# A change to a kernel

A Trainium2 kernel in Tile. Each change is traced through the code before it is run; then its result is given, and at the end why.

## The reference

~~~python
import jax, jax.numpy as jnp
from jax import lax
import numpy as np
D_MODEL = 1024
BATCH = 1
SEQ = 1024
DEPTH = 2
DEC_BATCH = 1
DEC_SEQ = 32
PAST_LEN = 256
CHUNK = 64
N_MIXERS = 2
N_SGU_LAYERS = (DEPTH + 1) // 2
N_POOL_LAYERS = DEPTH // 2
D_SGU = 2 * D_MODEL
SGU_GROUPS = 8
SGU_GROUP_DIM = D_SGU // SGU_GROUPS
SGU_LEN = 128
POOL_WINDOWS = (2, 4, 8, 16)
POOL_GROUPS = len(POOL_WINDOWS)
POOL_GROUP_DIM = D_MODEL // POOL_GROUPS
POOL_MAX_W = max(POOL_WINDOWS)
POOL_STATE = POOL_MAX_W - 1
D_FF = 4 * D_MODEL
N_MOD = 6
EPS = 1e-6
kernel_name = "hybrid_sgu_pool_stream_encoder_step"
def rmsnorm(x, g):
    xf = x.astype(jnp.float32)
    y = xf * lax.rsqrt(jnp.mean(xf * xf, axis=-1, keepdims=True) + EPS)
    return (y * g.astype(jnp.float32)).astype(x.dtype)
def sgu_chunk_mask():
    pos = jnp.arange(SGU_LEN)
    return (pos[None, :] // CHUNK) <= (pos[:, None] // CHUNK)
def sgu_mixer(h, w_in, g_v, w_s, b_s, w_out, T):
    bsz, L, _ = h.shape
    z = jax.nn.gelu(h @ w_in)
    u, v = jnp.split(z, 2, axis=-1)
    v = rmsnorm(v, g_v)
    vr = v.reshape(bsz, L // T, T, SGU_GROUPS, SGU_GROUP_DIM)
    w = w_s[:, :T, :T] * sgu_chunk_mask()[:T, :T].astype(w_s.dtype)
    s = jnp.einsum('gij,bnjgd->bnigd', w, vr)
    s = s + jnp.transpose(b_s[:, :T])[None, None, :, :, None]
    s = s.reshape(bsz, L, D_SGU)
    return (u * s) @ w_out, v
def pool_mixer(h_ext, n_out, w_grp, scale):
    bsz, L, _ = h_ext.shape
    hf = h_ext.astype(jnp.float32)
    csum = jnp.pad(jnp.cumsum(hf, axis=1), ((0, 0), (POOL_MAX_W, 0), (0, 0)))
    rows = jnp.arange(L - n_out, L)
    start = POOL_MAX_W + L - n_out
    outs = []
    for g, w in enumerate(POOL_WINDOWS):
        sl = slice(g * POOL_GROUP_DIM, (g + 1) * POOL_GROUP_DIM)
        win = csum[:, start:start + n_out, sl] - csum[:, start - w:start - w + n_out, sl]
        cnt = jnp.minimum(w, rows + 1).astype(jnp.float32)[None, :, None]
        outs.append(win / cnt)
    pooled = jnp.concatenate(outs, axis=-1) - hf[:, L - n_out:]
    pooled = pooled.astype(h_ext.dtype).reshape(bsz, n_out, POOL_GROUPS, POOL_GROUP_DIM)
    y = jnp.einsum('btgc,gcd->btgd', pooled, w_grp).reshape(bsz, n_out, D_MODEL)
    return y * scale
def trunk(x, c, pool_cache, g_norm, w_ada, b_ada, sgu_w_in, sgu_g_v, sgu_w_s, sgu_b_s,
          sgu_w_out, pool_w_grp, pool_scale, ffn_w_up, ffn_w_down):
    sample = pool_cache is not None
    L = x.shape[1]
    sgu_states, pool_states = [], []
    for i in range(DEPTH):
        mod = jax.nn.silu(c) @ w_ada[i] + b_ada[i]
        sh1, sc1, gt1, sh2, sc2, gt2 = jnp.split(mod[:, None, :], N_MOD, axis=-1)
        h = rmsnorm(x, g_norm[i, 0]) * (1 + sc1) + sh1
        j = i // N_MIXERS
        if i % N_MIXERS == 0:
            T = L if sample else SGU_LEN
            mix, v = sgu_mixer(h, sgu_w_in[j], sgu_g_v[j], sgu_w_s[j], sgu_b_s[j], sgu_w_out[j], T)
            if sample:
                sgu_states.append(v)
        else:
            h_ext = jnp.concatenate([pool_cache[j].astype(h.dtype), h], axis=1) if sample else h
            mix = pool_mixer(h_ext, L, pool_w_grp[j], pool_scale[j])
            pool_states.append(h_ext[:, h_ext.shape[1] - POOL_STATE:])
        x = x + gt1 * rmsnorm(mix, g_norm[i, 1])
        h = rmsnorm(x, g_norm[i, 2]) * (1 + sc2) + sh2
        f = jnp.square(jax.nn.relu(h @ ffn_w_up[i])) @ ffn_w_down[i]
        x = x + gt2 * rmsnorm(f, g_norm[i, 3])
    return x, sgu_states, pool_states
def setup_inputs(seed: int = 0) -> dict:
    key = jax.random.key(seed)
    ks = jax.random.split(key, 20)
    f32 = jnp.float32
    nrm = lambda k, shape, s=1.0: (jax.random.normal(k, shape, f32) * s)
    return {
        "x_prompt": nrm(ks[0], (BATCH, SEQ, D_MODEL)),
        "x_sample": nrm(ks[1], (DEC_BATCH, DEC_SEQ, D_MODEL)),
        "cache_pool": nrm(ks[2], (N_POOL_LAYERS, DEC_BATCH, POOL_STATE, D_MODEL)),
        "c_prompt": nrm(ks[3], (BATCH, D_MODEL)),
        "c_sample": nrm(ks[4], (DEC_BATCH, D_MODEL)),
        "g_norm": 1.0 + nrm(ks[5], (DEPTH, 4, D_MODEL), 0.05),
        "w_ada": nrm(ks[6], (DEPTH, D_MODEL, N_MOD * D_MODEL), 0.5 * D_MODEL ** -0.5),
        "b_ada": nrm(ks[7], (DEPTH, N_MOD * D_MODEL), 0.02),
        "sgu_w_in": nrm(ks[8], (N_SGU_LAYERS, D_MODEL, 2 * D_SGU), D_MODEL ** -0.5),
        "sgu_g_v": 1.0 + nrm(ks[9], (N_SGU_LAYERS, D_SGU), 0.05),
        "sgu_w_s": nrm(ks[10], (N_SGU_LAYERS, SGU_GROUPS, SGU_LEN, SGU_LEN), SGU_LEN ** -0.5),
        "sgu_b_s": 1.0 + nrm(ks[11], (N_SGU_LAYERS, SGU_GROUPS, SGU_LEN), 0.1),
        "sgu_w_out": nrm(ks[12], (N_SGU_LAYERS, D_SGU, D_MODEL), D_SGU ** -0.5),
        "pool_w_grp": nrm(ks[13], (N_POOL_LAYERS, POOL_GROUPS, POOL_GROUP_DIM, POOL_GROUP_DIM), POOL_GROUP_DIM ** -0.5),
        "pool_scale": 1.0 + nrm(ks[14], (N_POOL_LAYERS, D_MODEL), 0.1),
        "ffn_w_up": nrm(ks[15], (DEPTH, D_MODEL, D_FF), D_MODEL ** -0.5),
        "ffn_w_down": nrm(ks[16], (DEPTH, D_FF, D_MODEL), D_FF ** -0.5),
    }
def reference(x_prompt, x_sample, cache_pool, c_prompt, c_sample, g_norm, w_ada, b_ada,
              sgu_w_in, sgu_g_v, sgu_w_s, sgu_b_s, sgu_w_out, pool_w_grp, pool_scale,
              ffn_w_up, ffn_w_down):
    y_prompt, _, pool_p = trunk(x_prompt, c_prompt, None, g_norm, w_ada, b_ada, sgu_w_in,
                                sgu_g_v, sgu_w_s, sgu_b_s, sgu_w_out, pool_w_grp, pool_scale,
                                ffn_w_up, ffn_w_down)
    y_sample, sgu_s, pool_s = trunk(x_sample, c_sample, cache_pool, g_norm, w_ada, b_ada, sgu_w_in,
                                    sgu_g_v, sgu_w_s, sgu_b_s, sgu_w_out, pool_w_grp, pool_scale,
                                    ffn_w_up, ffn_w_down)
    state_pool_prompt = jnp.stack(pool_p, axis=0)
    state_sgu_sample = jnp.stack(sgu_s, axis=0)
    state_pool_sample = jnp.stack(pool_s, axis=0)
    return (y_prompt, y_sample, state_pool_prompt, state_sgu_sample, state_pool_sample)
_drawn_inputs = setup_inputs
def setup_inputs(seed=0):
    import zlib
    import numpy as np
    out = dict(_drawn_inputs(seed))
    spreads = {}
    factors = {}
    for name, (base, spread) in spreads.items():
        noise = np.random.default_rng([zlib.crc32(name.encode()), seed]).standard_normal(out[name].shape)
        drawn = base * np.exp(spread * noise) if base else spread * noise
        out[name] = __import__('jax').numpy.asarray(drawn.astype(out[name].dtype))
    for name, factor in factors.items():
        out[name] = (out[name] * factor).astype(out[name].dtype)
    return out
~~~

## The kernel

This version passes the check below. Parts that the changes do not touch are left out, as marked.

~~~python
from collections import deque
from contextlib import ExitStack
import concourse.bass as bass
import concourse.tile as tile
from concourse import mybir
from concourse.masks import make_identity
from concourse._compat import with_exitstack
F32 = mybir.dt.float32
F32R = mybir.dt.float32r
AF = mybir.ActivationFunctionType
ALU = mybir.AluOpType
AX = mybir.AxisListType
P = 128
D = 1024
KB = D // P
SEQ = 1024
DEC = 32
SGU = 2048
FF = 4096
EPS = 1e-6
HALO = 16
NV = 2
TILES = [(0, 384, 0), (384, 384, 0), (768, 256, DEC)]
NT = len(TILES)
W_SLOTS = 16
RAW_SLOTS = 3
WINDOWS = (2, 4, 8, 16)
# ... lines 28 to 53 left out
):
    nc = tc.nc
    act = nc.scalar.activation
    mm = nc.tensor.matmul
    time = {"pe": 0.0, "dve": 0.0}
    def tick(us):
        time["pe"] += us
        time["dve"] = max(time["dve"], time["pe"] - 4.0)
    def on_dve(op, fixed, rate):
        def run(out, *args, **kw):
            n = 1
            for k in out.shape[1:]:
                n *= k
            time["dve"] += fixed + n / rate
            return op(out, *args, **kw)
        return run
    tt = on_dve(nc.vector.tensor_tensor, 0.16, 930.0)
    stt = on_dve(nc.vector.scalar_tensor_tensor, 0.16, 840.0)
    ts = on_dve(nc.vector.tensor_scalar, 0.1, 930.0)
    def pool(name, **kw):
        return ctx.enter_context(tc.tile_pool(name=name, bufs=1, reuse_waits="tile", **kw))
# ... lines 75 to 78 left out
    dram = pool("dram", space=bass.MemoryType.DRAM)
    ncol = [p + s for _, p, s in TILES]
    segs = [
        [(0, p, 0)] + ([(p, s, 1)] if s else []) for _, p, s in TILES
    ]
    hh = [None] * NT
    hl = [None] * NT
    rows = [
        [(g_norm.rearrange("l f (k p) -> (l f k) p", p=P), 64)],
        [(b_ada.rearrange("l (k p) -> (l k) p", p=P), 96)],
        [
            (c_prompt.rearrange("o (k p) -> (o k) p", p=P), 8),
            (c_sample.rearrange("o (k p) -> (o k) p", p=P), 8),
            (pool_scale.rearrange("o (k p) -> (o k) p", p=P), 8),
            (sgu_g_v.rearrange("o (k p) -> (o k) p", p=P), 16),
        ],
    ]
    vecs = [
        (const if i == 1 else small).tile([P, sum(k for _, k in parts)], F32, name=f"vec{i}")
        for i, parts in enumerate(rows)
    ]
    acc = [const.tile([P, KB, HALO + n], F32, name=f"acc{t}") for t, n in enumerate(ncol)]
    xd = [dram.tile([P, KB, n], F32, name=f"xd{t}") for t, n in enumerate(ncol)]
    vd = dram.tile([SEQ + DEC, SGU], F32, name="vd")
    LAST = [(0, 0, P), (P, 0, P), (ncol[-1] - P, P - DEC, DEC)]
    xsd = dram.tile([DEC, KB, P // DEC, ncol[-1]], F32, name="xsd")
    ident = const.tile([P, P], F32, name="ident")
    make_identity(nc, ident)
    onesr = const.tile([P, P], F32R, name="ones")
    one = work.tile([P, 384], F32, tag="c", bufs=3, name="one")
    nc.vector.memset(one[:, :P], 1.0)
    nc.vector.tensor_copy(onesr, one[:, :P])
    ones = onesr.bitcast(F32)
    squares = small.tile([P, DEC], F32, name="squares")
    nc.vector.tensor_tensor(
        out=squares, in0=ident[:, 0:DEC], in1=ident[:, DEC : 2 * DEC], op=ALU.add
    )
    for i in (2, 3):
        nc.vector.tensor_tensor(
            out=squares, in0=squares, in1=ident[:, i * DEC : (i + 1) * DEC], op=ALU.add
        )
    inv = small.tile([P, 16], F32, name="inv")
    epsT = small.tile([P, 1], F32, name="eps")
    nc.vector.memset(epsT, EPS * D / P)
    for i in range(16):
        nc.vector.memset(inv[:, i : i + 1], 1.0 / (i + 1))
    def A(t, kb, c0=0, w=None):
        w = ncol[t] - c0 if w is None else w
        return acc[t][:, kb, HALO + c0 : HALO + c0 + w]
    def room(part, t, name, dtype=F32):
        return work.tile([P, KB, ncol[t]], dtype, tag=f"h{part}{t}", bufs=1, name=name)
    def ps_up(name):
        return psum.tile([P, 512], F32, tag="pu", bufs=2, name=name)
    def ps_dn(name):
        return psum.tile([P, 512], F32, tag="pd", bufs=3, name=name)
    def ps_ms(name):
        return psum.tile([P, 512], F32, tag="pm", bufs=3, name=name)
    def t_m(name):
        return work.tile([P, 384], F32, tag="m", bufs=3, name=name)
    def t_c(name):
        return work.tile([P, 384], F32, tag="c", bufs=3, name=name)
    def t_st(name):
        return small.tile([P, 4], F32, tag="st", bufs=6, name=name)
    def t_x(name, shape):
        return small.tile(shape, F32, tag="x3", bufs=3, name=name)
    def t_raw(name):
        return work.tile([P, 1024], F32, tag="raw", bufs=RAW_SLOTS, name=name)
    vec_rows = [t_m(f"row{i}") for i in range(3)]
    def load_vectors(i, part):
        at = sum(k for _, k in rows[i][: part.start])
        for ap, k in rows[i][part]:
            nc.scalar.dma_start(vec_rows[i][at : at + k, :P], ap)
            at += k
    csil = small.tile([P, KB, NV], F32, name="csil")
    csil32 = work.tile([P, NV, 256], F32, tag="aa", bufs=2, name="csil32").rearrange(
        "p v (k m) -> p (v k) m", m=32
    )[:, 0:KB, :]
    def turn_conditions():
        raw = vec_rows[2]
        nc.vector.memset(csil32, 0.0)
        act(out=raw[0:16, P : 2 * P], in_=raw[0:16, :P], func=AF.Silu)
        act(out=raw[0:16, 2 * P : 2 * P + 1], in_=epsT[0:16, :], func=AF.Sqrt)
        pt = ps_ms("csilT")
        nc.tensor.transpose(pt[:, 0:16], raw[0:16, P : 2 * P], ident[0:16, 0:16])
        nc.vector.tensor_copy(csil, pt[:, 0:16].rearrange("p (v k) -> p k v", v=NV))
        nc.vector.tensor_copy(csil32[:, :, 0:NV], csil)
    def turn_vectors():
        for raw, v in zip(vec_rows, vecs):
            n = v.shape[1]
            pt = ps_ms("rowT")
            nc.tensor.transpose(pt[:, :n], raw[:n, :P], ident[:n, :n])
            nc.vector.tensor_copy(v, pt[:, :n])
    gT = vecs[0]
# ... lines 172 to 174 left out
    def g_of(l, f):
        return gT[:, (l * 4 + f) * 8 : (l * 4 + f) * 8 + 8]
    ssx = small.tile([P, 9], F32, name="ssx")
    nc.vector.memset(ssx, 1.0)
    shift = small.tile([P, 2, 2, KB, NV], F32, name="shift")
    coef = small.tile([P, 2, 4, NV, KB], F32, name="coef")
    stream = []
    witem = {}
    def add_w(key, ap, shape):
        stream.append(("w", key, ap, shape))
# ... lines 185 to 211 left out
    def add_x(b):
        if b < 8:
            ap = x_prompt[0, b * P : (b + 1) * P, :]
        else:
            ap = x_sample[0]
        stream.append(("x", b, ap, None))
    def v_item(p, q):
        return (
            ("v", p, q),
            sgu_w_in[0][q * 256 : (q + 1) * 256, SGU + p * 512 : SGU + (p + 1) * 512].rearrange(
                "(k p) f -> p k f", p=P
            ),
            (2, 512),
        )
    def w_vpiece(p):
        for q in range(4):
            add_w(*v_item(p, q))
    def w_groups(n):
        gs, _ = mixes[n]
# ... lines 231 to 248 left out
        l, c, _ = passes[n]
# ... lines 250 to 273 left out
    def some_ada(n):
        for _ in range(min(n, len(rest))):
            add, l, j = rest.pop(0)
            add(l, j)
# ... lines 278 to 316 left out
    def in_raw(k):
        kind, key = stream[k][:2]
        return kind != "x" and not (kind == "ada" and k < first_ada)
# ... lines 320 to 326 left out
    def issue():
        while state["issued"] < len(stream):
# ... lines 329 to 337 left out
            else:
                r = work.tile([P, 1024], F32, tag="W", bufs=W_SLOTS, name=f"raw{k}")
# ... lines 340 to 349 left out
    def do_w(key, r):
        wh = work.tile([P, 1024], F32R, tag="W", bufs=W_SLOTS, name="wh_" + "_".join(map(str, key)))
        wl = work.tile([P, 1024], F32R, tag="W", bufs=W_SLOTS, name="wl_" + "_".join(map(str, key)))
        act(out=wh, in_=r, func=AF.Copy)
        witem[key] = (wh, wl)
        if key == ("v", 0, 0):
            late_lo.append(lambda: tt(out=wl, in0=r, in1=wh.bitcast(F32), op=ALU.subtract))
        else:
            tt(out=wl, in0=r, in1=wh.bitcast(F32), op=ALU.subtract)
# ... lines 359 to 411 left out
        def fold():
            x = s[:, :256].rearrange("p (h a j) -> p a h j", h=2, a=4)
            pb = gather(f"adat{l}_{sl}", [x[:, a, :, 0:NV] for a in range(4)])
            ada_finish(
                l, sl // 4, 2 * (sl % 4), pb[:, : 2 * NV].rearrange("p (k v) -> p k v", v=NV)
            )
        pe_folds.append(fold)
    def do_ada(l, sl, q, r, w):
        nq = w // 128
        if q == 0:
            aas = [
                work.tile([P, 512], F32, tag="aa", bufs=2, name=f"aa{l}_{sl}_{w}_{i}")
# ... lines 424 to 441 left out
        if i == 0:
            ada_acc["sums"] = small.tile([P, NV, DEC], F32, tag="sums", bufs=2, name=f"sums{l}_{which}")
        sums = ada_acc["sums"]
# ... lines 445 to 447 left out
        nb = w // DEC
# ... lines 449 to 458 left out
        def fold():
            state["folds"] -= 1
            x = sums.rearrange("p v (k a) -> p a v k", a=4)
            pa = gather(f"ada{l}_{which}", [x[:, a] for a in range(4)])
            ada_finish(l, which, 0, pa[:, : NV * KB].rearrange("p (v k) -> p k v", v=NV))
        defer(fold, fold_lag[0])
    fold_lag = [3.0]
    def defer(step, us=None):
        at = 0.0 if us is None else max(time["pe"], time["dve"]) + us
        deferred.append((at, step))
    def run_deferred(force=False):
        n = len(deferred)
        while n > 0 and (force or deferred[0][0] <= time["pe"]):
            deferred.pop(0)[1]()
            n -= 1
    def x_squares(b, r):
        nr = P if b < 8 else DEC
        act(
            out=junk[:nr, :, :P],
            in_=r[:nr],
            func=AF.Square,
            accum_out=ssx[:nr, b : b + 1],
        )
    def x_turn(b, r):
        t = min(b // 3, 2)
        c0 = (b - 3 * t) * P
        nr = P if b < 8 else DEC
        for half in range(2):
# ... lines 487 to 499 left out
    def do_x(b, r):
        x_squares(b, r)
        if b < 3:
            x_turn(b, r)
        else:
            x_turns.append(lambda: x_turn(b, r))
    def stream_ready():
        k = state["next"]
        if k >= len(stream):
            return False
        if stream[k][0] == "w":
            i = wpos[stream[k][1]] - W_SLOTS // 2
            return i < 0 or worder[i] in wdone
        return True
# ... lines 514 to 534 left out
    def folds_hold(kind, key):
        if kind not in ("ada", "wide"):
            return False
        ns = 4 if kind == "ada" else 2
        return key[2] == 0 and key[1] % ns == 0 and state["folds"] > 1
    def stream_waits():
        kind, key = stream[state["next"]][:2]
        if kind == "w":
            return bool(fillers) and wpos[key] > state["used"] + 5 and time["dve"] > time["pe"] + 1.0
        if folds_hold(kind, key):
            return True
        return kind in ("ada", "wide") and time["dve"] > time["pe"] + 0.5
    def need_w(key):
        state["used"] = max(state["used"], wpos[key])
        while key not in witem:
            assert stream_ready(), key
            stream_step()
        return witem[key]
    def need_ada(l, which):
        k = max(ada_last[(l, which * 4 + i)] for i in range(4))
        while state["next"] <= k:
            assert stream_ready()
            stream_step()
        run_deferred(True)
        run_deferred(True)
    def w_finish(key):
        wdone.add(key)
# ... lines 562 to 565 left out
        def open_(f):
            return force or gates.get(f[0], 0.0) <= time["pe"]
# ... lines 568 to 586 left out
    def weave(streams=1):
        if streams:
            n = 0
            run_deferred()
            while n < streams and stream_ready() and not stream_waits():
                stream_step()
                n += 1
        while time["dve"] < time["pe"] and fillers:
            if not pull():
                break
    def finish(tag):
        while any(f[0] == tag for f in fillers):
            pull(True)
    def spread(t, ss, tag, out, dg):
        npr, nsm = TILES[t][1], TILES[t][2]
        blk = [(c * P, P) for c in range(npr // P)] + ([(npr, nsm)] if nsm else [])
        nb = len(blk)
        ms, r0, q = t_st(f"ms_{tag}"), t_st(f"r0_{tag}"), t_st(f"q_{tag}")
# ... lines 605 to 608 left out
        stt(out=q[:, :nb], in0=q[:, :nb], scalar=-0.5, in1=ms[:, :nb], op0=ALU.mult, op1=ALU.mult)
        stt(out=r0[:, :nb], in0=q[:, :nb], scalar=1.5, in1=r0[:, :nb], op0=ALU.add, op1=ALU.mult)
        yield False
        pb = ps_ms(f"pb_{tag}")
        for b, (c0, w) in enumerate(blk):
            act(out=dg[:w, c0 : c0 + w], in_=ident[:w, :w], func=AF.Copy, scale=r0[:w, b : b + 1])
        for b, (c0, w) in enumerate(blk):
# ... lines 616 to 618 left out
    class Stat:
        def __init__(self, t, tag, split=True):
            self.t, self.tag, self.n, self.split = t, tag, ncol[t], split
        def square(self, k, src=None):
# ... lines 623 to 650 left out
            if k + w == KB and self.split:
                self.parts = [
                    work.tile([P, 384], F32R, tag=g, bufs=3, name=f"s{g}_{self.tag}") for g in "cm"
# ... lines 654 to 664 left out
        def finish(self, out):
# ... lines 666 to 672 left out
            r = work.tile([P, 384], F32, tag="rr", bufs=2, name=f"r_{self.tag}")[:, :n]
# ... lines 674 to 679 left out
            yield False
    def residual(st, l, cf, tag, out, store=True, stat=True):
        t = st.t
        n = ncol[t]
        xos = {}
        def load(k2):
            xos[k2] = t_x(f"xo_{tag}_{k2}", [P, 2, n])
            nc.sync.dma_start(xos[k2], xd[t][:, 2 * k2 : 2 * k2 + 2, :])
# ... lines 688 to 691 left out
        for half in range(2):
# ... lines 693 to 714 left out
        out.append(st2)
    def modulate(st, l, cf, sh, keep=False):
        t = st.t
        got = []
        yield from st.finish(got)
        yield from apply(t, l, cf, sh, got[0])
    def apply(t, l, cf, sh, r, keep=False):
        hh[t] = room("h", t, f"hh{l}_{cf}_{t}", F32R)
        hl[t] = room("l", t, f"hl{l}_{cf}_{t}", F32R)
# ... lines 724 to 726 left out
        for part in parts:
# ... lines 728 to 753 left out
    def first_norm(t):
        n = ncol[t]
        nb = 3
        cp = t_c(f"r_h0_{t}")
        got = []
        yield from spread(t, ssx[:, 3 * t : 3 * t + nb], f"h0_{t}", got, cp)
        act(out=cp[:, :n], in_=got[0][:, :n], func=AF.Copy)
        yield "statistics"
        yield from apply(t, 0, 0, 0, cp, keep=True)
    def products(ps, n, terms):
        last = len(terms) - 1
        tick(3 * len(terms) * (0.004 + n / 2265.0))
        for i, (wh, wl, rh, rl) in enumerate(terms):
            mm(ps[:, :n], wh, rh, start=i == 0, stop=False)
            mm(ps[:, :n], wh, rl, start=False, stop=False)
            mm(ps[:, :n], wl, rh, start=False, stop=i == last)
    ssqv = small.tile([P, 9, 4], F32, name="ssqv")
# ... lines 771 to 793 left out
    def v_end(ps, p, b):
        m = P if b < 8 else DEC
        vt = t_x(f"vt{p}_{b}", [P, 512])
        z = ps
        if b == 8:
            act(out=vt[:m, :], in_=ps[m : 2 * m, :], func=AF.Copy)
            tt(out=vt[:m, :], in0=vt[:m, :], in1=ps[:m, :], op=ALU.add)
            z = vt
        act(out=vt[:m, :], in_=z[:m, :], func=AF.Gelu_apprx_tanh)
        act(out=ps[:m, :], in_=vt[:m, :], func=AF.Square, accum_out=ssqv[:m, b, p : p + 1])
        nc.sync.dma_start(vd[b * P : b * P + m, p * 512 : (p + 1) * 512], vt[:m, :])
    def statistics(h):
        while next(h) != "statistics":
            pass
    def stream_to(kind, key):
        k = max(i for i, s in enumerate(stream) if s[0] == kind and s[1] == key)
        while state["next"] <= k:
            stream_step()
        run_deferred()
# ... lines 813 to 832 left out
    def early_end(bs):
        for b in bs:
            v_end(early_ps[b], 0, b)
    def conditions(q):
        stream_to("ada", (0, 4 + q, 1))
        stream_to("ada", (0, q, 1))
        pe_folds.pop(0)()
# ... lines 840 to 882 left out
        ps = ps_ms("pv0_5")
# ... lines 884 to 894 left out
        for _ in h2:
            pass
    hs = []
    for half in range(2):
        x = work.tile([P, 384], F32R, tag="rr", bufs=2, name=f"hs{half}")[:, : 8 * DEC].rearrange(
# ... lines 900 to 905 left out
    rv = small.tile([P, 9], F32, name="rv")
    rms = small.tile([P, 9, 2], F32, name="rms")
    def v_rms(t):
        c = slice(3 * t, 3 * t + 3)
        x, m, q = rv[:, c], rms[:, c, 0], rms[:, c, 1]
        nc.vector.tensor_reduce(out=x, in_=ssqv[:, c, :], op=ALU.add, axis=AX.X)
        ts(m, x, 1.0 / SGU, EPS, op0=ALU.mult, op1=ALU.add)
        act(out=x, in_=m, func=AF.Sqrt)
        nc.vector.reciprocal(out=x, in_=x)
        tt(out=q, in0=x, in1=x, op=ALU.mult)
        stt(out=q, in0=q, scalar=-0.5, in1=m, op0=ALU.mult, op1=ALU.mult)
        stt(out=x, in0=q, scalar=1.5, in1=x, op0=ALU.add, op1=ALU.mult)
# ... lines 918 to 921 left out
        ps = ps_dn(f"pv{p}_{b}")
# ... lines 923 to 951 left out
    def flush():
        while pending:
            pending.pop(0)()
    def t_hid(kind, name):
        return work.tile([P, 384], F32R, tag="h" + kind, bufs=5, name=name)
    def split(dst_hi, dst_lo, src, n):
        act(out=dst_hi[:, :n], in_=src[:, :n], func=AF.Copy)
        tt(out=dst_lo[:, :n], in0=src[:, :n], in1=dst_hi[:, :n].bitcast(F32), op=ALU.subtract)
    def accumulate(t, d, ps, first):
        n = ncol[t]
        if first:
            act(out=A(t, d), in_=ps[:, :n], func=AF.Copy)
        else:
            tt(out=A(t, d), in0=A(t, d), in1=ps[:, :n], op=ALU.add)
    def up_terms(wkey, t):
        wh, wl = need_w(wkey)
        return [
            (wh[:, k * P : (k + 1) * P], wl[:, k * P : (k + 1) * P], hh[t][:, k, :], hl[t][:, k, :])
            for k in range(KB)
        ]
    sgu_stack = ExitStack()
    sgu = sgu_stack.enter_context(tc.tile_pool(name="sgu", bufs=1, reuse_waits="tile"))
    def sgu_group(g):
        wt = sgu.tile([P, P], F32, tag="wt", bufs=2, name=f"wt{g}")
        nc.sync.dma_start(wt, sgu_w_s[0, g])
        bb = sgu.tile([P, P], F32, tag="bs", bufs=2, name=f"bs{g}")
        nc.scalar.dma_start(bb, sgu_b_s[0, g].partition_broadcast(P))
        def turn():
            pt = ps_ms(f"wsT{g}")
            nc.tensor.transpose(pt[:, :P], wt, ident)
            nc.vector.tensor_copy(wt, pt[:, :P])
            nc.vector.memset(wt[64:P, 0:64], 0.0)
        return wt, bb, [turn]
    def sgu_item(p, t, mix, after):
        gs, tiles = mixes[p]
        last = t == tiles[-1]
        n = ncol[t]
        col0, npr, nsm = TILES[t]
# ... lines 990 to 992 left out
        def inputs(g):
            vl = vls[g] = t_x(f"vl{g}_{t}", [P, 3, 256])
            nc.sync.dma_start(
                vl[:, :nch, :],
                vd[col0 : col0 + npr, g * 256 : (g + 1) * 256].rearrange("(c p) d -> p c d", p=P),
            )
            if nsm:
                nc.gpsimd.memset(vl[:, nch, :], 0.0)
                nc.sync.dma_start(
                    vl[:nsm, nch, :], vd[SEQ : SEQ + nsm, g * 256 : (g + 1) * 256]
                )
        def factors(g):
            wt, _, turn = mix[g]
            while turn:
                turn.pop()()
            wr = wrs[g] = t_m(f"wr{g}_{t}")
            for c in range(nch):
                b = col0 // P + c
                ts(wr[:, c * P : (c + 1) * P], wt, rv[:, b : b + 1], None, op0=ALU.mult)
            if nsm:
                nc.vector.memset(wr[:, npr : npr + nsm], 0.0)
                ts(wr[:nsm, npr : npr + nsm], wt[:nsm, :nsm], rv[:nsm, 8:9], None, op0=ALU.mult)
        us = []
        def up(g, k):
            if k == 0:
                inputs(g)
            ps = ps_up(f"pu{g}_{t}_{k}")
            products(ps, n, up_terms(("u", p, g, k), t))
            if k == 0:
                factors(g)
            if last:
                w_finish(("u", p, g, k))
            u = t_m(f"u{g}_{t}_{k}")
            act(out=u[:, :n], in_=ps[:, :n], func=AF.Gelu_apprx_tanh)
            us.append(u)
        def gate(g):
# ... lines 1029 to 1050 left out
            for k, sp in enumerate(sps):
                f = 2 * g + k
                s = t_c(f"s{g}_{t}_{k}")
                stt(
                    out=s[:, :npr].rearrange("p (c j) -> p c j", j=P),
                    in0=sp[:, :npr].rearrange("p (c j) -> p c j", j=P),
                    scalar=gvT[:, f : f + 1],
                    in1=bb.unsqueeze(1).broadcast_to([P, nch, P]),
# ... lines 1059 to 1061 left out
                if nsm:
                    stt(
                        out=s[:, npr : npr + nsm],
                        in0=sp[:, npr : npr + nsm],
                        scalar=gvT[:, f : f + 1],
                        in1=bb[:, :nsm],
# ... lines 1068 to 1074 left out
        def down():
            for d in range(KB):
                ps = ps_dn(f"po{gs[0]}_{t}_{d}")
                terms = []
                for j, (a, b) in enumerate(hid):
                    wh, wl = need_w(("o", p, gs[j // 2], d // 4))
                    o = (j % 2) * 512 + (d % 4) * P
                    terms.append((wh[:, o : o + P], wl[:, o : o + P], a[:, :n], b[:, :n]))
                products(ps, n, terms)
                accumulate(t, d, ps, gs[0] == 0)
                if d == 0 and after is not None:
                    st = Stat(t, f"rs_{t}")
                if after is not None:
                    st.square(d)
                if last and d % 4 == 3:
                    for g in gs:
                        w_finish(("o", p, g, d // 4))
                weave(d % 2)
            if after is not None:
                after(st)
        for j in range(4):
            up(gs[j // 2], j % 2)
# ... lines 1097 to 1102 left out
    def ffn_item(p, t, after):
        l, c, tiles = passes[p]
        last = t == tiles[-1]
        n = ncol[t]
        hid = []
        def up(j):
            ps = ps_up(f"pf{l}_{c}_{t}_{j}")
            products(ps, n, up_terms(("up", p, j), t))
            if last:
                w_finish(("up", p, j))
            r = t_m(f"r{l}_{c}_{t}_{j}")
            act(out=r[:, :n], in_=ps[:, :n], func=AF.Relu)
            a, b = t_hid("h", f"fh{l}_{c}_{t}_{j}"), t_hid("l", f"fl{l}_{c}_{t}_{j}")
            act(out=r[:, :n], in_=r[:, :n], func=AF.Square)
            split(a, b, r, n)
            hid.append((a, b))
        def down():
            for d in range(KB):
                ps = ps_dn(f"pg{l}_{c}_{t}_{d}")
                wh, wl = need_w(("dn", p, d // 2))
                terms = []
                for j in range(4):
                    o = j * 256 + (d % 2) * P
                    a, b = hid[j]
                    terms.append((wh[:, o : o + P], wl[:, o : o + P], a[:, :n], b[:, :n]))
                products(ps, n, terms)
                accumulate(t, d, ps, c == 0)
                if d == 0 and after is not None:
                    st = Stat(t, f"rf{l}_{t}", l == 0 or t < NT - 1)
                if after is not None:
                    st.square(d)
                    if l == 1 and t == NT - 1:
                        scale_last(d)
                        if d in (2, 4, 6):
                            turn_last(d - 2)
                            turn_last(d - 1)
                if last and d % 2 == 1:
                    w_finish(("dn", p, d // 2))
                weave(d % 2)
            if after is not None:
                after(st)
        for j in range(4):
            up(j)
            weave()
            if j == 0:
                flush()
        pending.append(down)
    last_ps = {}
    def scale_last(d):
        t = NT - 1
        if d == 0:
            last_ps["x"], last_ps["raw"] = (
                room(part, 0, f"xlast_{part}").rearrange("p k n -> p (k n)").rearrange(
                    "p (b d) -> p b d", d=D
                )
                for part in "hl"
            )
            src = xsd.rearrange("c k q n -> c (k q) n")
            for i, (c0, r0, nr) in enumerate(LAST):
                for r1 in range(r0, r0 + nr, DEC):
                    nc.sync.dma_start(
                        last_ps["raw"][r1 : r1 + DEC, i, :].rearrange("p (m n) -> p m n", n=DEC),
                        src[:, :, c0 + r1 : c0 + r1 + DEC],
                    )
        if d in (3, 4, 5):
            i, r0, nr = d - 3, LAST[d - 3][1], LAST[d - 3][2]
            nc.vector.transpose(
                out=last_ps["x"][r0 : r0 + nr, i, :], in_=last_ps["raw"][r0 : r0 + nr, i, :]
            )
        for c0, w, v in segs[t]:
            a = A(t, d, c0, w)
            act(out=a, in_=a, func=AF.Copy, scale=coef[:, 1, 3, v, d : d + 1])
    def turn_last(d):
        half = d // 4
        for i, (c0, _, _) in enumerate(LAST):
            if d % 4 == 0:
                take = ps_up if half == 0 and i < 2 else (ps_ms if half == 0 or i < 2 else ps_dn)
                last_ps[(i, half)] = take(f"yT{i}_{half}")
            nc.tensor.transpose(
                last_ps[(i, half)][:, (d % 4) * P : (d % 4 + 1) * P], A(NT - 1, d, c0, P), ident
            )
    def mix_to_ffn(st, l):
        t = st.t
        out = []
        need_ada(l, 2)
        yield from residual(st, l, 1, f"r1_{l}_{t}", out)
        if l == 1 and t == NT - 1:
            for q in range(P // DEC):
                nc.sync.dma_start(xsd[:, :, q, :], acc[t][DEC * q : DEC * (q + 1), :, HALO:])
        need_ada(l, 4)
        yield from modulate(out[0], l, 2, 3)
    def to_ffn0(st):
        fillers.append((f"ffn0_{st.t}", mix_to_ffn(st, 0)))
    for p, (gs, tiles) in enumerate(mixes):
        mix = {g: sgu_group(g) for g in gs}
        for t in tiles:
            sgu_item(p, t, mix, to_ffn0 if gs[-1] == 7 else None)
    sgu_stack.close()
    late = pool("late")
    pool_ext = {}
    def to_pool(st):
        t = st.t
        n = ncol[t]
        npr, nsm = TILES[t][1], TILES[t][2]
        def run():
            need_ada(0, 5)
            out = []
            yield from residual(st, 0, 3, f"r2_0_{t}", out)
            need_ada(1, 1)
            got = []
            yield from out[0].finish(got)
            r = got[0]
            if nsm:
                ext = t_m("ext")
                pool_ext["e"] = ext.rearrange("p (k c) -> p k c", k=KB)
                for half in range(2):
                    cr = t_x(f"cache{half}", [P, 512])
                    nc.sync.dma_start(cr[:15, :], cache_pool[0, 0, :, half * 512 : (half + 1) * 512])
                    pt = ps_ms(f"cacheT{half}")
                    for i in range(4):
                        k = half * 4 + i
                        nc.tensor.transpose(
                            pt[:, i * 16 : i * 16 + 15], cr[:15, i * P : (i + 1) * P], ident[:15, :15]
                        )
                    nc.vector.tensor_copy(
                        pool_ext["e"][:, half * 4 : half * 4 + 4, 1:16],
                        pt[:, :64].rearrange("p (a b) -> p a b", a=4)[:, :, 0:15],
                    )
                nc.vector.memset(pool_ext["e"][:, :, 0:1], 0.0)
                yield False
            for k in range(KB):
                for c0, w, v in segs[t]:
                    a = A(t, k, c0, w)
                    stt(
                        out=a,
                        in0=a,
                        scalar=coef[:, 1, 0, v, k : k + 1],
                        in1=r[:, c0 : c0 + w],
                        op0=ALU.mult,
                        op1=ALU.mult,
                    )
                    dst = a if v == 0 else pool_ext["e"][:, k, 16 : 16 + w]
                    act(
                        out=dst,
                        in_=a,
                        func=AF.Identity,
# ... lines 1249 to 1252 left out
            if t == 0:
                nc.vector.memset(acc[0][:, :, 0:HALO], 0.0)
            if t + 1 < NT:
                nc.vector.tensor_copy(acc[t + 1][:, :, 0:HALO], acc[t][:, :, n : n + HALO])
            yield 0.5 if t == NT - 1 else False
# ... lines 1258 to 1276 left out
            for src, w, dst0, nm in parts:
                for g in range(4):
# ... lines 1279 to 1293 left out
                    body = cur[:, :, HALO:]
                    hsrc = src[:, 2 * g : 2 * g + 2, HALO:]
                    dst = acc[t][:, 2 * g : 2 * g + 2, HALO + dst0 : HALO + dst0 + w]
                    win = WINDOWS[g]
                    first = t == 0
                    if first:
# ... lines 1300 to 1305 left out
                        tt(
                            out=dst[:, :, 0:win],
                            in0=cur[:, :, HALO : HALO + win],
                            in1=hsrc[:, :, 0:win],
                            op=ALU.subtract,
                        )
                    o = win if first else 0
                    stt(
                        out=dst[:, :, o:],
                        in0=body[:, :, o:],
                        scalar=1.0 / win,
# ... lines 1317 to 1322 left out
            for g in range(4):
# ... lines 1324 to 1327 left out
                else:
                    wg = late.tile([P, 2, 256], F32, tag="wg", bufs=1, name=f"wg{t}_{g}")
                nc.sync.dma_start(wg, pool_w_grp[0, g].rearrange("(k p) d -> p k d", p=P))
                pss = []
                for e in range(2):
                    ps = ps_dn(f"pp{t}_{g}_{e}")
                    for k in range(2):
                        mm(ps[:, :n], wg[:, k, e * P : (e + 1) * P], A(t, 2 * g + k), start=k == 0, stop=k == 1)
                    pss.append(ps)
                for e in range(2):
# ... lines 1338 to 1341 left out
        fillers.append((f"ffn1_{t}", run()))
    def run_ffn(l, after):
        for p, (pl, c, tiles) in enumerate(passes):
            if pl != l:
                continue
            for t in tiles:
                if c == 0:
                    if any(f[0] == f"ffn{l}_{t}" for f in fillers):
                        flush()
                    finish(f"ffn{l}_{t}")
                ffn_item(p, t, after if c == 7 else None)
    run_ffn(0, to_pool)
    def to_out(st):
        t = st.t
        col0, npr, nsm = TILES[t]
        blocks = [
            (c * P, P, y_prompt[0, col0 + c * P : col0 + (c + 1) * P, :]) for c in range(npr // P)
        ]
        if nsm:
            blocks.append((npr, nsm, y_sample[0]))
        def last():
            turn_last(KB - 2)
            pn = ps_dn("pn_last")
            nb = len(LAST)
            for k in (0, KB - 1):
                if k > 0:
                    turn_last(KB - 1)
                for i, (c0, _, _) in enumerate(LAST):
                    mm(
                        pn[:, 2 * i : 2 * i + 2],
                        st.sq[:, k, c0 : c0 + P],
                        ones[:, 0:2],
                        start=k == 0 and i == 0,
                        stop=k > 0 and i == nb - 1,
                        skip_group_check=True,
                    )
            sums = pn[:, : 2 * nb].rearrange("p (b c) -> p b c", c=2)[:, :, 0]
            r, q = (t_st(f"{x}_last")[:, :nb] for x in ("r", "q"))
            act(out=r, in_=sums, func=AF.Abs_reciprocal_sqrt, scale=1.0 / D)
            tt(out=q, in0=r, in1=r, op=ALU.mult)
            stt(out=q, in0=sums, scalar=-0.5 / D, in1=q, op0=ALU.mult, op1=ALU.mult)
            stt(out=r, in0=q, scalar=1.5, in1=r, op0=ALU.add, op1=ALU.mult)
            xt = last_ps["x"]
            dsts = [dst for _, _, dst in blocks]
            for i, (_, r0, nr) in enumerate(LAST):
                rows = slice(r0, r0 + nr)
                for half in range(2):
                    d = slice(half * 512, half * 512 + 512)
                    stt(
                        out=xt[rows, i, d],
                        in0=last_ps[(i, half)][rows, :],
                        scalar=r[rows, i : i + 1],
                        in1=xt[rows, i, d],
                        op0=ALU.mult,
                        op1=ALU.add,
                    )
                    nc.sync.dma_start(dsts[i][:, d], xt[rows, i, d])
            yield False
        def run():
            need_ada(1, 5)
            if t == NT - 1:
                yield from last()
                return
            yield from residual(st, 1, 3, f"r2_1_{t}", [], store=False, stat=False)
            turned = room("h", t, f"turned{t}")
            dst = y_prompt[0, col0 : col0 + npr, :].rearrange(
                "(b i) (k q c) -> q k i b c", i=DEC, q=P // DEC, c=DEC
            )
            for k in range(KB):
                time["dve"] += 0.1 + npr / 930.0
                nc.vector.transpose(out=turned[:, k, :], in_=A(t, k))
                for q in range(P // DEC):
                    (nc.gpsimd if q == 3 else nc.sync).dma_start(
                        dst[q, k],
                        turned[DEC * q : DEC * (q + 1), k, :].rearrange("p (b c) -> p b c", c=DEC),
                    )
                yield False
        fillers.append((f"out_{t}", run()))
    run_ffn(1, to_out)
    flush()
    for t in range(NT):
        finish(f"out_{t}")
_INS = [
# ... lines 1425 to 1428 left out
_OUTS = [
# ... lines 1430 to 1435 left out
def kernel(**inputs):
# ... lines 1437 to 1445 left out
    for name in _INS:
        a = _np.ascontiguousarray(inputs[name])
        arrays[f"in_{name}_dram"] = a
        args.append(
            nc.dram_tensor(
# ... lines 1451 to 1453 left out
    for i, (shape, dtype) in enumerate(_OUTS):
        dt = _mybir.dt.from_np(_np.dtype(dtype))
        args.append(nc.dram_tensor(f"out_{i}_dram", shape, dt, kind="ExternalOutput").ap())
    with _tile.TileContext(nc) as tc:
        tile_stream_encoder_step(tc, *args)
    r = _run(nc, [arrays], core_ids=[0])
    return tuple(r.results[0][f"out_{i}_dram"] for i in range(len(_OUTS)))
~~~

## The check

Each version is built for the chip and then run in the instruction-level simulator with its race detector on. The run must end, and the outputs must be finite and agree with the reference within bounds. A version can fail by a data race, a semaphore race, a deadlock, NaN or inf, wrong values, a read of memory that it has not written, or a refusal by the build. The simulator fills memory that was never written with NaN and refuses most reads of bytes that still belong to an earlier tile. Tile gives a tile its slot at its first write; tiles of one tag take their slots in the order in which the code first writes them, while other ready work may be reordered; a deadlock over slots is found when the kernel is built.

## Change 1, to the kernel above

~~~diff
--- before.py
+++ after.py
@@ -100,7 +100,7 @@
     acc = [const.tile([P, KB, HALO + n], F32, name=f"acc{t}") for t, n in enumerate(ncol)]
     xd = [dram.tile([P, KB, n], F32, name=f"xd{t}") for t, n in enumerate(ncol)]
     vd = dram.tile([SEQ + DEC, SGU], F32, name="vd")
-    LAST = [(0, 0, P), (P, 0, P), (ncol[-1] - P, P - DEC, DEC)]
+    LAST = (0, P)
     xsd = dram.tile([DEC, KB, P // DEC, ncol[-1]], F32, name="xsd")
     ident = const.tile([P, P], F32, name="ident")
     make_identity(nc, ident)
@@ -1120,13 +1120,15 @@
             for d in range(KB):
                 ps = ps_dn(f"pg{l}_{c}_{t}_{d}")
                 wh, wl = need_w(("dn", p, d // 2))
+                final = l == 1 and t == NT - 1 and after is not None
                 terms = []
                 for j in range(4):
                     o = j * 256 + (d % 2) * P
                     a, b = hid[j]
                     terms.append((wh[:, o : o + P], wl[:, o : o + P], a[:, :n], b[:, :n]))
                 products(ps, n, terms)
-                accumulate(t, d, ps, c == 0)
+                with tc.issue_after(last_ps["turned"]) if final and d == 5 else ExitStack():
+                    accumulate(t, d, ps, c == 0)
                 if d == 0 and after is not None:
                     st = Stat(t, f"rf{l}_{t}", l == 0 or t < NT - 1)
                 if after is not None:
@@ -1141,6 +1143,8 @@
                 weave(d % 2)
             if after is not None:
                 after(st)
+        if l == 1 and c == 6 and t == NT - 1:
+            load_last()
         for j in range(4):
             up(j)
             weave()
@@ -1148,39 +1152,60 @@
                 flush()
         pending.append(down)
     last_ps = {}
+    def load_last():
+        raw = room("l", 0, "xlast_l").rearrange("p k n -> p (k n)")
+        src = xsd.rearrange("c k q n -> c (k q) n")
+        for i, c0 in enumerate(LAST):
+            for r1 in range(0, P, DEC):
+                nc.sync.dma_start(
+                    raw[r1 : r1 + DEC, i * D : (i + 1) * D].rearrange("p (m n) -> p m n", n=DEC),
+                    src[:, :, c0 + r1 : c0 + r1 + DEC],
+                )
+        for g in range(P // DEC):
+            nc.sync.dma_start(
+                raw[DEC * g : DEC * (g + 1), 2 * D : 2 * D + 256].rearrange(
+                    "p (m n) -> p m n", n=DEC
+                ),
+                src[:, 8 * g : 8 * (g + 1), TILES[-1][1] :],
+            )
+        last_ps["raw"] = raw
     def scale_last(d):
         t = NT - 1
         if d == 0:
-            last_ps["x"], last_ps["raw"] = (
-                room(part, 0, f"xlast_{part}").rearrange("p k n -> p (k n)").rearrange(
-                    "p (b d) -> p b d", d=D
-                )
-                for part in "hl"
-            )
-            src = xsd.rearrange("c k q n -> c (k q) n")
-            for i, (c0, r0, nr) in enumerate(LAST):
-                for r1 in range(r0, r0 + nr, DEC):
-                    nc.sync.dma_start(
-                        last_ps["raw"][r1 : r1 + DEC, i, :].rearrange("p (m n) -> p m n", n=DEC),
-                        src[:, :, c0 + r1 : c0 + r1 + DEC],
-                    )
-        if d in (3, 4, 5):
-            i, r0, nr = d - 3, LAST[d - 3][1], LAST[d - 3][2]
-            nc.vector.transpose(
-                out=last_ps["x"][r0 : r0 + nr, i, :], in_=last_ps["raw"][r0 : r0 + nr, i, :]
-            )
+            last_ps["x"] = room("h", 0, "xlast_h").rearrange("p k n -> p (k n)")
+        if d in (1, 2, 3):
+            c = slice((d - 1) * D, min(d * D, 2 * D + 256))
+            last_ps["turned"] = nc.vector.transpose(
+                out=last_ps["x"][:, c], in_=last_ps["raw"][:, c]
+            ).ins
+        if d == KB - 1:
+            for c0, w, v in segs[t]:
+                a = A(t, d, c0, w)
+                ts(a, a, coef[:, 1, 3, v, d : d + 1], None, op0=ALU.mult)
+            return
         for c0, w, v in segs[t]:
             a = A(t, d, c0, w)
             act(out=a, in_=a, func=AF.Copy, scale=coef[:, 1, 3, v, d : d + 1])
     def turn_last(d):
         half = d // 4
-        for i, (c0, _, _) in enumerate(LAST):
+        for i, c0 in enumerate(LAST):
             if d % 4 == 0:
-                take = ps_up if half == 0 and i < 2 else (ps_ms if half == 0 or i < 2 else ps_dn)
-                last_ps[(i, half)] = take(f"yT{i}_{half}")
+                last_ps[(i, half)] = (ps_up if half == 0 else ps_ms)(f"yT{i}_{half}")
             nc.tensor.transpose(
                 last_ps[(i, half)][:, (d % 4) * P : (d % 4 + 1) * P], A(NT - 1, d, c0, P), ident
             )
+        if d == 0:
+            last_ps["s"] = ps_ms("yTs")
+        q = d // 2 * DEC
+        mm(
+            last_ps["s"][q : q + DEC, d % 2 * P : d % 2 * P + P],
+            A(NT - 1, d, TILES[-1][1], DEC),
+            ident,
+            start=True,
+            stop=True,
+            tile_position=(0, q),
+            skip_group_check=True,
+        )
     def mix_to_ffn(st, l):
         t = st.t
         out = []
@@ -1362,40 +1387,61 @@
         def last():
             turn_last(KB - 2)
             pn = ps_dn("pn_last")
-            nb = len(LAST)
+            cols = [slice(c0, c0 + P) for c0 in LAST]
             for k in (0, KB - 1):
-                if k > 0:
-                    turn_last(KB - 1)
-                for i, (c0, _, _) in enumerate(LAST):
+                for i in range(2):
                     mm(
                         pn[:, 2 * i : 2 * i + 2],
-                        st.sq[:, k, c0 : c0 + P],
+                        st.sq[:, k, cols[i]],
                         ones[:, 0:2],
                         start=k == 0 and i == 0,
-                        stop=k > 0 and i == nb - 1,
+                        stop=False,
                         skip_group_check=True,
                     )
-            sums = pn[:, : 2 * nb].rearrange("p (b c) -> p b c", c=2)[:, :, 0]
-            r, q = (t_st(f"{x}_last")[:, :nb] for x in ("r", "q"))
+                for q in range(0, P, DEC):
+                    mm(
+                        pn[q : q + DEC, 4:6],
+                        st.sq[:, k, npr:],
+                        ones[:, 0:2],
+                        start=False,
+                        stop=k > 0,
+                        tile_position=(0, q),
+                        skip_group_check=True,
+                    )
+            turn_last(KB - 1)
+            sums = pn[:, :6].rearrange("p (b c) -> p b c", c=2)[:, :, 0]
+            r, q = (t_st(f"{x}_last")[:, :3] for x in ("r", "q"))
             act(out=r, in_=sums, func=AF.Abs_reciprocal_sqrt, scale=1.0 / D)
             tt(out=q, in0=r, in1=r, op=ALU.mult)
             stt(out=q, in0=sums, scalar=-0.5 / D, in1=q, op0=ALU.mult, op1=ALU.mult)
             stt(out=r, in0=q, scalar=1.5, in1=r, op0=ALU.add, op1=ALU.mult)
             xt = last_ps["x"]
-            dsts = [dst for _, _, dst in blocks]
-            for i, (_, r0, nr) in enumerate(LAST):
-                rows = slice(r0, r0 + nr)
+            for i in range(2):
                 for half in range(2):
                     d = slice(half * 512, half * 512 + 512)
+                    x = xt[:, i * D + half * 512 : i * D + half * 512 + 512]
                     stt(
-                        out=xt[rows, i, d],
-                        in0=last_ps[(i, half)][rows, :],
-                        scalar=r[rows, i : i + 1],
-                        in1=xt[rows, i, d],
+                        out=x,
+                        in0=last_ps[(i, half)],
+                        scalar=r[:, i : i + 1],
+                        in1=x,
                         op0=ALU.mult,
                         op1=ALU.add,
                     )
-                    nc.sync.dma_start(dsts[i][:, d], xt[rows, i, d])
+                    nc.sync.dma_start(blocks[i][2][:, d], x)
+            x = xt[:, 2 * D : 2 * D + 256]
+            stt(
+                out=x,
+                in0=last_ps["s"][:, :256],
+                scalar=r[:, 2:3],
+                in1=x,
+                op0=ALU.mult,
+                op1=ALU.add,
+            )
+            for g in range(P // DEC):
+                nc.scalar.dma_start(
+                    blocks[2][2][:, g * 256 : (g + 1) * 256], x[DEC * g : DEC * (g + 1), :]
+                )
             yield False
         def run():
             need_ada(1, 5)
~~~

### Trace

1. Hunks in order.
   - `LAST = (0, P)`: two full 128-column blocks; the 32 sample columns leave it.
   - `ffn_item.down`: `issue_after(last_ps["turned"])` around `accumulate` at d = 5 of the final item.
   - `ffn_item`: `load_last()` at l = 1, c = 6, t = 2, before the ups.
   - `load_last`: tag `hl0`, sync DMAs out of `xsd`.
   - `scale_last`: `xlast_h` (tag `hh0`), three DVE transposes at d = 1, 2, 3, and d = 7 scaling moved from ACT to DVE.
   - `turn_last`: PSUM tags `pu`, `pm`; a new tile `yTs`, filled by column-tiled matmuls.
   - `last`: `pn` columns 0:6, three scaled sums, new stores, sample stores on the ACT queue.

2. Layout of `raw`. `room("l", 0)` is [128, 8, 384], flattened to 3072 floats. Blocks use 0:1024 and 1024:2048, samples 2048:2304, so it fits. For i = 0 and r1 = 0, `raw[0:32, 0:1024]` viewed as (m, n) is [32, 32, 32], and `src[:, :, 0:32]` has m = 8·4 = 32: shapes agree. For i = 1 and r1 = 96 the columns are 224:256. Samples: g = 3 takes m 24:32 and columns 256:288 into rows 96:128, [32, 8, 32] on both sides. The transposes cover slices 0:1024, 1024:2048 and 2048:min(3072, 2304). Every byte read was loaded.

3. Values after the DVE transpose. The Trainium skill's VectorE page says it transposes independent 32×32 blocks. `raw[r1+c, 32m+n]` holds `xsd[c, m, c0+r1+n]`, so the result at row r1+n, column 32m+c is feature 32m+c of token c0+r1+n; `xsd` was written with q as the 32-partition block, so m = 4k+q names the right feature. For samples, row 32g+n, column 32m+c is feature 256g+32m+c of sample n. The store `blocks[2][2][:, g * 256 : (g + 1) * 256]` reads rows 32g:32g+32, which matches.

4. Does `load_last` read `xsd` too early? `xsd` is filled in `mix_to_ffn` for t = 2, and `finish(f"ffn{l}_{t}")` runs it at c = 0. At c = 6 those four DMAs are already in the code, and q = 0..3 cover all of [32, 8, 4, 288]. Closed by that finish call.

5. Does the early allocation collide with `hl[0]`? The passes list is left out. If tile 0's c = 7 is written after the load in the code, then its `up_terms` still read `hl[0][:, k, :]` there. The list still names the old tile, and the new one of tag `hl0` with `bufs=1` can take its slot only after all accessors of the old one. The loads then stand back until those ups finish. Do those ups need anything from the loads? They need weights and `hh`/`hl` only; `raw` is first consumed in the c = 7, t = 2 down. No cycle from these ups; the sync loads become ready later, and other ready work may pass. If tile 2 runs in passes of its own, after tile 0's c = 7, the slot is free once tile 0's accesses of tag `hl0` are done. Either way the readers stay intact.

6. `xlast_h` in `hh0`. Earlier owners are `hh` of tile 0 and perhaps `turned0`, in `to_out`. Its first write moves from d = 3 to d = 1. If filler out_0 has begun `turned0`, xlast_h waits for the remaining transposes of `A(0, k)` and their stores. These depend on tile 0 only. If it has not begun, `turned0` comes afterwards and waits for `last`. The last filler does not read `turned0`. No cycle shown.

7. Does the ordering edge close a cycle? Transpose d = 3 is stored in `last_ps["turned"]`; at d = 5 the c = 7 accumulate takes the `tt` branch on VectorE, the same engine. `final` is false for c ≠ 7, so the key exists when read. The transpose needs `raw`, and the `hh0` slot; neither needs the d = 5 accumulate of tile 2. While it stands back, its `pd` tile stays taken, but the transposes do not need later PE work: tile 0's ups precede it. Closed.

8. `.ins` on the returned transpose: the printed code nowhere else uses that attribute, and nothing contradicts it. This stays a small residue.

9. Final scaling. `ts(a, a, coef[...], None, op0=ALU.mult)` gives a [P,1] scalar, as `factors` does with `rv`. For d = 7 segs are columns 0:256 and 256:288, both scaled before the return. `st.square(7)` precedes `scale_last(7)` in the code and reads the unscaled A; the in-place dependency is tracked. VectorE accepts SBUF for both operands.

10. `turn_last` slots. d = 0: two `pu` and one `pm` (`yTs`). d = 4: two `pm`. So `pm` holds 3 of 3, as before (`yT2_0`, `yT0_1`, `yT1_1`); `pd` now holds one fewer. Calls come for d = 0..5 at trips 2, 4, 6, then 6 and 7 in `last`.

11. `yTs` matmuls. lhsT is [128, 32], rhs is [128, 128], out [32, 128]. d = 0: rows 0:32, columns 0:128; d = 1: same rows, columns 128:256; d = 7: q = 96, columns 128:256. Does the d = 1 `start=True` destroy d = 0? The skill's PSUM page says the first-matmul flag clears bits over bank × quadrants, not data, and nothing accumulates here, so columns 0:128 keep their values. Output start equals the column of `tile_position=(0, q)`. Row tile is 0 for all with the full 128 rows, so no clash of different row tiles in one bank. All 128 rows × 256 columns are written before the reading `stt`, because `turn_last(KB - 1)` stands ahead of it. Features: 256·(d//2) + 128·(d%2), agreeing with step 3. The operands are fp32, so identity products keep the values as the pool stage's fp32 matmuls do.

12. `pn`. First matmul: i = 0, k = 0, start, M = 128: clears the bits of all four quadrants. i = 1 writes columns 2:4 with bits clear, hence overwrites. q = 0, 32, 64, 96 write columns 4:6, each its own quadrant, bits clear, overwrite. At k = 7 all add. No second start in the bank. The full-width columns never get a stop; the skill states that last_mm has no effect, and `skip_group_check=True` is set; earlier, too, blocks 0 and 1 never had one. `st.sq[:, k, npr:]` is 256:288 of 288, inside the range the older 160:288 slice read.

13. Sums. `pn[:, :6]` as (3, 2), first of each pair: [128, 3], all written. Column 2 on row q+n is sample n's sum, repeated in each quadrant, so `r[:, 2:3]` suits the row layout 32g+n. `t_st` has 4 columns, 3 are used.

14. Final `stt` calls: one PSUM input, one SBUF input, both from partition 0, scalar from SBUF: legal. The [128,512] outputs at i·1024 + half·512 are what `blocks[i][2][:, d]` stores, [128, 512]. The samples go out on the ACT queue, plain fp32, legal.

15. Weighing. No faulty index, bank or write was found. The riskiest new access is the early reuse of `hl0` while `hl[0]` may still have readers; the one-slot tag, with the new tile waiting for all old accessors, closes it. The residue is the unseen passes list and the builder's handling of the new edge with slot waits. The forecast is a pass.

Verdict before the run: it passes the check (chance of passing: 75 in 100).

### Result

The version passed the check.

## Why change 1 passed

A near version gave wrong values:

~~~text
output 0 (1, 1024, 1024): relative error 2.295e-01 (under 2e-2 is asked for); farthest at (0, 884, 135): -10.212706565856934 for -4.213946342468262
output 1 (1, 32, 1024): relative error 5.382e-07 (under 2e-2 is asked for); farthest at (0, 4, 395): 0.36085671186447144 for 0.36086127161979675
output 2 (1, 1, 15, 1024): relative error 5.735e-07 (under 2e-2 is asked for); farthest at (0, 0, 4, 600): -2.8728883266448975 for -2.8728833198547363
output 3 (1, 1, 32, 2048): relative error 5.964e-07 (under 2e-2 is asked for); farthest at (0, 0, 12, 783): 6.96449089050293 for 6.964483261108398
[cut]
~~~

From that version to this one:

~~~diff
--- before.py
+++ after.py
@@ -1404,5 +1404,5 @@
                         st.sq[:, k, npr:],
                         ones[:, 0:2],
-                        start=k == 0,
+                        start=False,
                         stop=k > 0,
                         tile_position=(0, q),
~~~

The place most easily broken is `pn`, one bank holding three sums per row. The first matmul (`start=k == 0 and i == 0`, 128 output rows) clears the written-bits of all four quadrants. The other k = 0 writes then find clear bits and overwrite; the `KB - 1` writes find set bits and add.

The column-tiled writes `pn[q : q + DEC, 4:6]` keep this right by `start=False`. The near version had `start=k == 0` there. Each of its four starts cleared a whole bank in its quadrant, columns 0:4 included, after the k = 0 block sums were written. The `KB - 1` block matmuls then overwrote those sums.

The message fits. The worst element, token 884, is row 116 of the block starting at 768; the value has the right sign and is too large, as from a sum that is too small. Output 1 stays at 5.382e-07: columns 4:6 are written after their own clear and added to later. That only the last tile's prompt tokens are wrong follows from the code; the message prints one token.

The deciding rule is in the Trainium skill's PSUM page: a first matmul clears bits, not data, over the 2 KiB bank × the quadrants written. The `start=True` matmuls into `yTs` are safe because nothing accumulates there.

On a chip. No chip run of this version is shown, and a pass in the simulator leaves that open.

The trace in hindsight. The forecast was right. Step 12 decided it: one start over all four quadrants, no second start in the bank, and `KB - 1` adding everywhere. The near run confirms exactly that point. Step 11 separates the harmless starts in `yTs`, whose data survive the clear. 

The pass settles, for the builder and simulator, the open doubts of steps 5 to 8: early reuse of `hl0`, the `hh0` slot, the edge from `issue_after`, and `.ins`. Step 5 rested on the left-out passes list, and handled both cases for the readers of `hl[0]`; step 7's freedom from a cycle rested partly on the same list.

To carry over. When column-tiled matmuls join a PSUM bank where full-width sums are still accumulating, check that no later start touches the same bank and quadrant, even at disjoint columns, before those sums are complete.
